# A change to a kernel

A Trainium2 kernel in raw Bass. Each change is traced through the code before it is run; then its result is given, and at the end why.

## The inputs

From the reference program:

~~~python
D_MODEL = 1024
BATCH = 1
SEQ = 512
DEPTH = 1
ATT_GROUPS = ((128, 1), (512, 4), (2048, 16))
N_ATT_GROUPS = 3
ATT_HEADS_PER_GROUP = 4
ATT_HEAD_DIM = 128
N_ATT_HEADS = N_ATT_GROUPS * ATT_HEADS_PER_GROUP
ATT_GROUP_WIDTH = ATT_HEADS_PER_GROUP * ATT_HEAD_DIM
ATT_BLOCK = 128
ML_HEADS = 8
ML_QK_DIM = 64
ML_V_DIM = 128
ML_QK_WIDTH = ML_HEADS * ML_QK_DIM
ML_V_WIDTH = ML_HEADS * ML_V_DIM
ML_CHUNK = 64
CONV_WIDTH = 4
D_FF = 4 * D_MODEL
N_BUCKETS = 32
MAX_DISTANCE = 2048
N_BRANCHES = 2
EPS = 1e-6
IN_SPLITS = (
    N_ATT_GROUPS * ATT_GROUP_WIDTH,
    N_ATT_GROUPS * ATT_GROUP_WIDTH,
    N_ATT_GROUPS * ATT_GROUP_WIDTH,
    ML_QK_WIDTH,
    ML_QK_WIDTH,
    ML_V_WIDTH,
    ML_V_WIDTH,
    ML_HEADS,
    ML_HEADS,
    N_BRANCHES * D_MODEL,
)
D_IN = sum(IN_SPLITS)
kernel_name = 'hybrid_dilated_attn_mlstm_block'
_drawn_inputs = setup_inputs
def setup_inputs(seed: int = 0) -> dict:
    key = jax.random.key(seed)
    ks = jax.random.split(key, 20)
    f32 = jnp.float32
    def w(k, shape, fan_in, gain=1.0):
        return jax.random.normal(k, shape, f32) * (gain * fan_in ** -0.5)
    def gain_vec(k, shape):
        return 1.0 + 0.02 * jax.random.normal(k, shape, f32)
    gate_bias_offset = jnp.stack([jnp.zeros((ML_HEADS,), f32),
                                  jnp.linspace(3.0, 6.0, ML_HEADS, dtype=f32)])
    return {
        'x': jax.random.normal(ks[0], (BATCH, SEQ, D_MODEL), f32),
        'c': jax.random.normal(ks[1], (BATCH, D_MODEL), f32),
        'w_ada': w(ks[2], (DEPTH, D_MODEL, 6 * D_MODEL), D_MODEL, 0.5),
        'b_ada': 0.02 * jax.random.normal(ks[3], (DEPTH, 6 * D_MODEL), f32),
        'norm1_g': gain_vec(ks[4], (DEPTH, D_MODEL)),
        'norm2_g': gain_vec(ks[5], (DEPTH, D_MODEL)),
        'w_in': w(ks[6], (DEPTH, D_MODEL, D_IN), D_MODEL),
        'b_if': gate_bias_offset + 0.1 * jax.random.normal(ks[7], (DEPTH, 2, ML_HEADS), f32),
        'conv_w': w(ks[8], (DEPTH, CONV_WIDTH, 2 * ML_QK_WIDTH), CONV_WIDTH),
        'conv_b': 0.02 * jax.random.normal(ks[9], (DEPTH, 2 * ML_QK_WIDTH), f32),
        'q_norm_g': gain_vec(ks[10], (DEPTH, ATT_HEAD_DIM)),
        'k_norm_g': gain_vec(ks[11], (DEPTH, ATT_HEAD_DIM)),
        'rel_bias': 0.5 * jax.random.normal(ks[12], (N_BUCKETS, N_ATT_HEADS), f32),
        'mlstm_norm_g': gain_vec(ks[13], (DEPTH, ML_V_WIDTH)),
        'w_att_out': w(ks[14], (DEPTH, ATT_GROUP_WIDTH, D_MODEL), ATT_GROUP_WIDTH),
        'w_ml_out': w(ks[15], (DEPTH, ML_V_WIDTH, D_MODEL), ML_V_WIDTH),
        'w_out': w(ks[16], (DEPTH, D_MODEL, D_MODEL), D_MODEL),
        'w_ff1': w(ks[17], (DEPTH, D_MODEL, D_FF), D_MODEL),
        'w_ff2': w(ks[18], (DEPTH, D_FF, D_MODEL), D_FF),
    }
def setup_inputs(seed=0):
    import zlib
    import numpy as np
    out = dict(_drawn_inputs(seed))
    spreads = {}
    factors = {'norm1_g': 8.0,
     'norm2_g': 6.129,
     'conv_b': 64.0,
     'q_norm_g': 8.0,
     'k_norm_g': 8.0,
     'rel_bias': 4.803,
     'mlstm_norm_g': 38.786}
    for name, (base, spread) in spreads.items():
        noise = np.random.default_rng([zlib.crc32(name.encode()), seed]).standard_normal(out[name].shape)
        drawn = base * np.exp(spread * noise) if base else spread * noise
        out[name] = __import__('jax').numpy.asarray(drawn.astype(out[name].dtype))
    for name, factor in factors.items():
        out[name] = (out[name] * factor).astype(out[name].dtype)
    return out
~~~

## The kernel

This version passes the check below. Parts that the changes do not touch are left out, as marked.

~~~python
from contextlib import ExitStack
import math
import numpy as np
import concourse.bass as bass
from concourse import mybir
ALU = mybir.AluOpType
ACT = mybir.ActivationFunctionType
AX = mybir.AxisListType
F32 = mybir.dt.float32
F32R = mybir.dt.float32r
P = 128
KB = 1024
SEQ = 512
D = 1024
DC = D // P
TT = SEQ // P
D_FF = 4 * D
NBUCK = 32
MAXDIST = 2048
GROUPS = ((128, 1), (512, 4), (2048, 16))
NG = 3
AH = 4
DH = 128
MLH = 8
DK = 64
DV = 128
TAPS = 4
EPS = 1e-6
NEG = -1e30
C_AQ, C_AK, C_AV = 0, NG * AH * DH, 2 * NG * AH * DH
C_MQ = 3 * NG * AH * DH
C_MV = C_MQ + 2 * MLH * DK
C_MO = C_MV + MLH * DV
C_MI = C_MO + MLH * DV
C_MF = C_MI + MLH
C_GA = C_MF + MLH
C_GB = C_GA + D
TW = (3 * P - 1, 2 * P - 1, 2 * P - 1)
TO = (0, TW[0], TW[0] + TW[1])
TSUM = sum(TW)
U_CONV = 0
U_MO = 8
U_MV = 16
U_ATT = 24
U_YML = 60
U_YATT = 76
U_OUT = 92
U_FF = 100
N_UNITS = 164
RING = 4
WARM = 6
def bucket_of(dist):
    exact = NBUCK // 2
    d = np.maximum(dist, exact).astype(np.float32)
    large = exact + (np.log(d / np.float32(exact)) / np.float32(math.log(MAXDIST / exact))
                     * np.float32(NBUCK - exact)).astype(np.int32)
    return np.where(dist < exact, dist, np.minimum(large, NBUCK - 1))
def bucket_one_hot():
    m = np.zeros((NBUCK + 1, TSUM), np.float32)
    for g, (window, dil) in enumerate(GROUPS):
        for x in range(TW[g]):
            delta = (2 * P - 1 if g == 0 else P - 1) - x
            if 0 <= delta <= window // dil:
                m[int(bucket_of(np.array(delta * dil))), TO[g] + x] = 1.0
            else:
                m[NBUCK, TO[g] + x] = NEG
    return m
def block_kernel(nc, x, c, w_ada, b_ada, norm1_g, norm2_g, w_in, b_if, conv_w, conv_b, q_norm_g, k_norm_g,
# ... lines 69 to 71 left out
    def at(name, kb, shape, dt=F32):
        off = base + int(kb * KB)
        assert off + 4 * int(np.prod(shape[1:])) <= limit, name
        return nc.alloc_sbuf_tensor_at(name, shape, dt, offset=off)
    xT = at("xT", 0, [P, DC, SEQ])
# ... lines 77 to 79 left out
    uhi = at("uhi", 64, [P, DC, SEQ], F32R)
    ulo = at("ulo", 80, [P, DC, SEQ], F32R)
# ... lines 82 to 88 left out
    rows = at("rows", 120.5, [P, 3, SEQ])
# ... lines 90 to 99 left out
    n1rs = at("n1rs", 192, [P, SEQ])
    adabuf = at("adabuf", 160, [P, 3, 2 * D])
    adabuf3 = at("adabuf3", 104, [P, 3, 2 * D])
    ada3 = at("ada3", 96, [P, 2 * D])
    mqk = at("mqk", 128, [P, DC, SEQ])
    mo = at("mo", 144, [P, DC, SEQ])
    cpad = at("cpad", 184, [P, 2, SEQ + TAPS - 1])
    cacc = at("cacc", 188.0625, [P, 2, SEQ])
    csig = at("csig", 192.0625, [P, SEQ])
    csum = at("csum", 184, [MLH, SEQ])
    frow = at("frow", 156, [NG * AH, TSUM])
    negM = at("negM", 194.125, [32 + MLH, SEQ], F32R)
    EW = (0, 512, 896, 1152, 1280)
    expd = at("expd", 160, [P, TT, SEQ])
    dcl = at("dcl", 168, [P, TT, P])
    wts = at("wts", 170, [P, 2, EW[4]])
    vext = at("vext", 180, [P, 2, TT, DV + 1])
    mvT = at("mvT", 184.125, [P, SEQ])
    hn = at("hn", 186.125, [P, TT, DV])
# ... lines 119 to 158 left out
    CO = 204.25
    ident = at("ident", CO, [P, P])
    ones = at("ones", CO + 0.5, [P, P])
# ... lines 162 to 181 left out
    N_VEC = 114
    ps = nc.alloc_psum_tensor("ps", [P, 8, 512], F32)
    f_dram = nc.dram_tensor("toeplitz_rows", (NG * AH, TSUM), F32)
    with ExitStack() as ctx:
        def sem(name):
            return ctx.enter_context(nc.semaphore(name))
# ... lines 188 to 202 left out
        lf_a, lf_b, rows_ok, eT_t, eT_ok = (sem("lf_abs"), sem("lf_log"), sem("rows_ready"), sem("e_transposed"),
                                            sem("e_columns"))
        em_ok = sem("exp_neg_m")
        fr_mm, fr_sb, flip_mm, bias_ok = sem("frow_product"), sem("frow_sbuf"), sem("bias_flipped"), sem("bias_ready")
        cv_acc, cv_sig, mqk_ok, mo_ok = sem("conv_sum"), sem("conv_sigmoid"), sem("mqk_ready"), sem("mo_ready")
        mv_t, vx_ok = sem("mv_transposed"), sem("v_ready")
        st_hi, st_lo, pad_ok = sem("stack_hi"), sem("stack_lo"), sem("pad_zeroed")
# ... lines 210 to 231 left out
            def cols_of(w, c0, kc=DC, r0=0):
                return w[r0:r0 + kc * P, c0:c0 + P].rearrange("(k p) n -> p k n", p=P), kc
# ... lines 234 to 255 left out
        def kchunks(u):
            return AH if U_YATT <= u < U_OUT and (u - U_YATT) % 2 else DC
        def taken(eng, u):
            eng.wait_ge(bank_read[u % 2], u // 2 + 1)
# ... lines 260 to 262 left out
        def _(sp):
            sp.dma_start(crow[0:DC, :], c.rearrange("b (a p) -> (b a) p", p=P)).then_inc(c_in, 16)
            sp.dma_start(xtok[:], x[0].rearrange("(t p) d -> p t d", p=P)).then_inc(x_in, 16)
            def ada(i):
                if i >= 3:
                    sp.wait_ge(ada_acc, i - 2)
                g, k = divmod(i, 8)
                dst = adabuf if i < 16 else adabuf3
                sp.dma_start(dst[:, i % 3, :], w_ada[0, k * P:(k + 1) * P, 2 * D * g:2 * D * (g + 1)]).then_inc(
                    ada_in[i % 3], 16)
            def weights(u):
                if u >= RING:
                    sp.wait_ge(w_lo, u - RING + 1)
                src, kc = slab(u)
                sp.dma_start(wraw[:, u % RING, 0:kc, :], src).then_inc(w_in_sem[u % RING], 16)
            for i in range(8):
                ada(i)
                if i == 2:
# ... lines 281 to 283 left out
                    sp.dma_start(ifraw[:, :, 32:32 + MLH],
                                 w_in2[:, C_MF:C_MF + MLH].rearrange("(k p) n -> p k n", p=P)).then_inc(if_in, 16)
            for u in range(RING):
                weights(u)
# ... lines 288 to 310 left out
        def _(pool):
# ... lines 312 to 322 left out
            def low(u):
                pool.wait_ge(w_hi, u + 1)
                kc, s = kchunks(u), u % RING
                nc.gpsimd.tensor_tensor(wlo[:, s, 0:kc, :], wraw[:, s, 0:kc, :], whi[:, s, 0:kc, :].bitcast(F32),
                                        ALU.subtract).then_inc(w_lo, 1)
            pool.wait_ge(x_rs, 1)
            for d in range(DC):
                nc.gpsimd.tensor_tensor(xn[:, d, :], xT[:, d, :], n1rs[:], ALU.mult).then_inc(xn_ok, 1)
                if d == 5:
                    low(0)
            def mask(h):
                pool.wait_ge(ex_dg, h + 1)
                nc.gpsimd.affine_select(out=diagonal, in_=diagonal, compare_op=ALU.is_ge, fill=0.0, base=0,
                                        pattern=[[0, TT], [1, P]], channel_multiplier=-1).then_inc(ex_msk, 1)
# ... lines 337 to 346 left out
        def _(act):
            count = [0]
            def link(ins):
                count[0] += 1
                ins.then_inc(act_step, 1)
                act.wait_ge(act_step, count[0])
            def high(u):
                act.wait_ge(w_in_sem[u % RING], 16 * (u // RING + 1))
                if u >= RING:
                    act.wait_ge(unit_done, u - RING + 1)
                kc, s = kchunks(u), u % RING
                nc.scalar.copy(whi[:, s, 0:kc, :], wraw[:, s, 0:kc, :]).then_inc(w_hi, 1)
            G = lambda u: ps[:, u % 2, :]
            def rows_of(a, r0, n):
                act.dma_start(vrows[r0:r0 + n, :], a).then_inc(vec_in, 16)
# ... lines 362 to 371 left out
            act.dma_start(relb[0:NBUCK, :], rel_bias).then_inc(oh_in, 16)
            act.dma_start(bif[0:MLH, :], b_if[0, 0:1, :].rearrange("a h -> h a")).then_inc(bif_in, 16)
            act.dma_start(bif[32:32 + MLH, :], b_if[0, 1:2, :].rearrange("a h -> h a")).then_inc(bif_in, 16)
            nc.scalar.preload_act_table_set("natural_log_exp_and_others")
            act.wait_ge(c_t, 1)
            nc.scalar.activation(scE, ps[:, 7, 0:DC], ACT.Exp, scale=-1.0).then_inc(silu_e, 1)
            for d in range(DC):
                act.wait_ge(x_t, d + 1)
# ... lines 380 to 387 left out
            link(nc.scalar.activation(n1rs[:], ps[:, 6, :], ACT.Ln, scale=1.0 / D, bias=small[:, 109:110]))
            nc.scalar.activation(n1rs[:], n1rs[:], ACT.Exp, scale=-0.5).then_inc(x_rs, 1)
            act.wait_ge(vec_t, 1)
            nc.scalar.copy(cols[:, 0:N_VEC], ps[:, 4, 0:N_VEC]).then_inc(vec_c, 1)
# ... lines 392 to 394 left out
            for u in range(RING - 1):
                high(u)
            act.wait_ge(ada_ok, 1)
            for d in range(DC):
                act.wait_ge(xn_ok, d + 1)
                nc.scalar.activation(uhi[:, d, :], xn[:, d, :], ACT.Identity, scale=a1[:, d:d + 1],
                                     bias=sh1[:, d:d + 1]).then_inc(u_hi, 1)
                if d == 1:
                    high(RING - 1)
            act.wait_ge(lf_a, 1)
            link(nc.scalar.activation(rows[32:40, 1, :], rows[32:40, 1, :], ACT.Exp, scale=-1.0))
            nc.scalar.activation(rows[32:40, 1, :], rows[32:40, 1, :], ACT.Ln, bias=1.0).then_inc(lf_b, 1)
            def after(u):
                act.wait_ge(unit_done, u + 1)
                if u + RING < N_UNITS:
                    high(u + RING)
            for u in range(U_CONV, U_MO):
                after(u)
                if u >= 2:
                    act.wait_ge(cv_acc, u - 1)
                else:
                    act.wait_ge(pad_ok, 1)
                nc.scalar.copy(cpad[:, u % 2, TAPS - 1:], G(u)).then_inc(bank_read[u % 2], 1)
                act.wait_ge(cv_acc, u + 1)
                if u >= 1:
                    act.wait_ge(mqk_ok, u)
                nc.scalar.activation(csig[:], cacc[:, u % 2, :], ACT.Sigmoid).then_inc(cv_sig, 1)
            def m_stack(h):
                own, other = (slice(DK * b, DK * b + DK) for b in (h % 2, 1 - h % 2))
                act.wait_ge(mqk_ok, 5 + h // 2)
                if h >= 2:
                    act.wait_ge(ms_mm, 4 * (h - 1))
                nc.scalar.copy(kst[h % 2][own, :], mqk[own, 4 + h // 2, :])
                nc.scalar.copy(qst[h % 2][own, :], mqk[own, h // 2, :])
                nc.scalar.copy(qsw[h % 2][other, :], mqk[own, h // 2, :]).then_inc(st_hi, 1)
            for u in range(U_MO, U_MV):
# ... lines 431 to 433 left out
                if u == U_MO:
                    act.wait_ge(bias_ok, 1)
                nc.scalar.activation(mo[:, u - U_MO, :], G(u), ACT.Sigmoid).then_inc(bank_read[u % 2], 1)
            nc.scalar.preload_act_table_set("natural_log_exp_and_others")
            act.wait_ge(eT_ok, 1)
            nc.scalar.activation(emT, eT[:, 1], ACT.Exp).then_inc(em_ok, 1)
            def m_exp(h):
                if h >= 1:
                    act.wait_ge(wt_ok, 4 * h)
                act.wait_ge(dc_ok, h + 1)
                nc.scalar.activation(diagonal, dcl[:], ACT.Exp).then_inc(ex_dg, 1)
                for j in range(TT - 1):
                    last = nc.scalar.activation(expd[:, j, (j + 1) * P:], ps[:, 5, (j + 1) * P:SEQ], ACT.Exp,
                                                bias=eT[:, 0, j, h:h + 1])
                last.then_inc(ex_ok, 1)
            def m_high(h):
                act.wait_ge(hg_ok, h + 1)
                nc.scalar.copy(hhi[:, h, :], hg[:]).then_inc(h_hi, 1)
            def m_norm(h):
                act.wait_ge(nq_ok, h + 1)
                for i in range(TT):
                    last = nc.scalar.activation(hn[:, i, :], ps[:, 6 + i // 2, (i % 2) * 256:(i % 2) * 256 + DV],
                                                ACT.Square, accum_out=ss[:, i:i + 1])
                last.then_inc(nsq, 1)
                act.wait_ge(nrr, h + 1)
                link(nc.scalar.activation(nv, nv, ACT.Ln, scale=1.0 / DV, bias=small[:, 109:110]))
                nc.scalar.activation(nv, nv, ACT.Exp, scale=-0.5).then_inc(nrs, 1)
            for h in range(MLH):
                u = U_MV + h
                after(u)
                if h >= 1:
                    act.wait_ge(mv_t, h)
                nc.scalar.copy(mvT[:], G(u)).then_inc(bank_read[u % 2], 1)
                m_exp(h)
                if h >= 2:
                    m_high(h - 2)
                if h >= 1:
                    m_norm(h - 1)
                if h < MLH - 1:
                    m_stack(h + 1)
            def exps(j):
                g = j % NG
                h = j // NG
                act.wait_ge(mx_ok, j + 1)
                for t in range(TT):
                    lo = P if g == 0 and t == 0 else 0
                    w = 2 * P if g == 0 else P
                    last = nc.scalar.activation(prob[:, t, lo:w], sbias[:, t, lo:w], ACT.Exp,
                                                bias=stats[:, 0, g, t, h:h + 1], accum_out=stats[:, 1, g, t, h:h + 1])
                last.then_inc(pr_ok, 1)
            def o_copy(j):
                g, h = j % NG, j // NG
                dil = GROUPS[g][1]
                act.wait_ge(pv_mm, j + 1)
                nc.scalar.copy(outT[:, j, :].rearrange("p (s r) -> p s r", r=dil),
                               ps[:, 7, :].rearrange("p (r s) -> p s r", r=dil)).then_inc(o_ok, 1)
            def rstd(n):
                act.wait_ge(qk_ss, n + 1)
                if n >= 2:
                    act.wait_ge(qk_n, n - 1)
                link(nc.scalar.activation(rsb[:, n % 2, :], ps[:, 6, :], ACT.Ln, scale=1.0 / DH, bias=small[:, 109:110]))
                nc.scalar.activation(rsb[:, n % 2, :], rsb[:, n % 2, :], ACT.Exp, scale=-0.5).then_inc(qk_rs, 1)
            for s in range(36):
                u = U_ATT + s
# ... lines 498 to 520 left out
            for t in range(16):
# ... lines 522 to 529 left out
                if t == 5:
                    act.wait_ge(md_ok, 1)
                    nc.scalar.activation(mrow[:], mrow[:], ACT.Exp).then_inc(me_ok, 1)
                if part == 0:
                    if n >= 1:
                        taken(act, u - 1)
                    nc.scalar.activation(gsig[:], G(u), ACT.Sigmoid).then_inc(bank_read[u % 2], 1)
                if t >= 9 and t % 2 == 1:
                    h = (t - 9) // 2
                    act.wait_ge(att_f, h + 1)
                    nc.scalar.copy(ahi[:, h, :], mtmp[:, 0, :]).then_inc(a_hi, 1)
            for t in range(16):
# ... lines 542 to 544 left out
                if part == 0:
                    taken(act, u - 1)
                    nc.scalar.activation(gsig[:], G(u), ACT.Sigmoid).then_inc(bank_read[u % 2], 1)
                else:
                    act.wait_ge(y_ok, n + 1)
                    nc.scalar.copy(yhi[:, n, :], ybuf[:, n % 2, :]).then_inc(y_hi, 1)
            nc.scalar.preload_act_table_set("natural_log_exp_and_others")
            for n in range(DC):
# ... lines 553 to 556 left out
                dst = sq2[:, n % 2, :] if n else sqacc[:]
                nc.scalar.activation(dst, xT[:, n, :], ACT.Square).then_inc(s2_ok, 1)
            act.wait_ge(s2_mm, 1)
            link(nc.scalar.activation(rs2[:], ps[:, 6, :], ACT.Ln, scale=1.0 / D, bias=small[:, 109:110]))
            nc.scalar.activation(rs2[:], rs2[:], ACT.Exp, scale=-0.5).then_inc(r2_ok, 1)
            for d in range(DC):
                act.wait_ge((v_f, v_g)[d % 2], d // 2 + 1)
                nc.scalar.activation(uhi[:, d, :], xa[:, d, :], ACT.Identity, bias=sh2[:, d:d + 1]).then_inc(v_hi, 1)
            for q in range(4):
                for j in range(8):
# ... lines 567 to 587 left out
        def _(dve):
            count = [0]
            V = nc.vector
            def link(ins):
                count[0] += 1
                ins.then_inc(dve_step, 1)
                dve.wait_ge(dve_step, count[0])
            G = lambda u: ps[:, u % 2, :]
            V.memset(relb[32:33, :], 1.0).then_inc(if_zero, 1)
            V.memset(ifraw[:], 0.0).then_inc(if_zero, 1)
            V.memset(ones[:], 1.0).then_inc(consts, 1)
            V.memset(selr[:].bitcast(F32), 0.0)
            dve.wait_ge(consts, 1)
# ... lines 601 to 611 left out
            def ada(i):
                dve.wait_ge(ada_in[i % 3], 16 * (i // 3 + 1))
                if i >= 1:
                    dve.wait_ge(ada_acc, i)
                g, k = divmod(i, 8)
                dst = (ada1, ada2, ada3)[g][:]
                src = (adabuf, adabuf, adabuf3)[g][:, i % 3, :]
                if k == 0:
                    V.tensor_scalar(dst, src, sc[:, k:k + 1], None, ALU.mult).then_inc(ada_acc, 1)
                else:
                    V.scalar_tensor_tensor(out=dst, in0=src, scalar=sc[:, k:k + 1], in1=dst,
                                           op0=ALU.mult, op1=ALU.add).then_inc(ada_acc, 1)
# ... lines 624 to 633 left out
            for d in range(DC):
                dve.wait_ge(xn_ok, d + 1)
                if d >= 2:
                    dve.wait_ge(u_lo, d - 1)
                link(V.tensor_scalar(n1t[:, d % 2, :], xn[:, d, :], a1[:, d:d + 1], sh1[:, d:d + 1], ALU.mult,
                                     ALU.add))
                dve.wait_ge(u_hi, d + 1)
                V.tensor_tensor(ulo[:, d, :], n1t[:, d % 2, :], uhi[:, d, :].bitcast(F32), ALU.subtract).then_inc(
                    u_lo, 1)
            dve.wait_ge(if_mm, 1)
            dve.wait_ge(bif_in, 32)
            z, az = rows[32:40, 0, :], rows[32:40, 1, :]
            link(V.tensor_scalar(z, ps[32:40, 2, :], bif[32:40, :], None, ALU.add))
            V.scalar_tensor_tensor(out=az, in0=z, scalar=-1.0, in1=z, op0=ALU.mult, op1=ALU.max).then_inc(lf_a, 1)
            link(V.tensor_scalar(rows[0:8, 0, :], ps[0:8, 2, :], bif[0:8, :], None, ALU.add))
            link(V.tensor_scalar(z, z, 0.0, None, ALU.min))
            dve.wait_ge(lf_b, 1)
            link(V.tensor_tensor(rows[0:8, 1, :], z, az, ALU.subtract))
            link(V.memset(rows[0:8, 2, :], 1.0))
            link(V.tensor_tensor_scan(csum[:], rows[0:8, 2, :], rows[0:8, 1, :], 0.0, ALU.mult, ALU.add))
            link(V.tensor_tensor(rows[0:8, 0, :], rows[0:8, 0, :], csum[:], ALU.subtract))
            link(V.tensor_tensor_scan(rows[0:8, 1, :], rows[0:8, 2, :], rows[0:8, 0, :], 0.0, ALU.mult, ALU.max))
            link(V.scalar_tensor_tensor(out=rows[0:8, 2, :], in0=csum[:], scalar=-1.0, in1=rows[0:8, 1, :],
                                        op0=ALU.mult, op1=ALU.subtract))
            link(V.memset(negM[:].bitcast(F32), 0.0))
            link(V.tensor_scalar(negM[0:MLH, :], rows[0:8, 1, :], -1.0, None, ALU.mult))
            V.scalar_tensor_tensor(out=negM[32:32 + MLH, :], in0=rows[0:8, 1, :], scalar=-1.0,
                                   in1=negM[0:MLH, :].bitcast(F32), op0=ALU.mult, op1=ALU.subtract).then_inc(rows_ok, 1)
            V.memset(cpad[:, :, 0:TAPS - 1], 0.0).then_inc(pad_ok, 1)
            dve.wait_ge(pad_ok, 1)
            def silu_mul(u):
                dve.wait_ge(cv_sig, u + 1)
                V.scalar_tensor_tensor(out=mqk[:, u, :], in0=cacc[:, u % 2, :], scalar=1.0 if u < 4 else DK ** -0.5,
                                       in1=csig[:], op0=ALU.mult, op1=ALU.mult).then_inc(mqk_ok, 1)
            for u in range(U_CONV, U_MO):
                taken(dve, u)
                cw = lambda t: cols[:, K_CW + DC * t + u:K_CW + DC * t + u + 1]
                link(V.tensor_scalar(cacc[:, u % 2, :], cpad[:, u % 2, TAPS - 1:], cw(TAPS - 1),
                                     cols[:, K_CB + u:K_CB + u + 1], ALU.mult, ALU.add))
                for t in range(TAPS - 1):
                    ins = V.scalar_tensor_tensor(out=cacc[:, u % 2, :], in0=cpad[:, u % 2, t:t + SEQ], scalar=cw(t),
                                                 in1=cacc[:, u % 2, :], op0=ALU.mult, op1=ALU.add)
                    if t < TAPS - 2:
                        link(ins)
                ins.then_inc(cv_acc, 1)
                if u >= 1:
                    silu_mul(u - 1)
# ... lines 681 to 700 left out
            def m_gate(h):
                dve.wait_ge(ht_mm, h + 1)
                if h >= 1:
                    dve.wait_ge(h_hi, h)
                    dve.wait_ge(h_lo, h)
                V.scalar_tensor_tensor(out=hg[:], in0=ps[:, 4, :], scalar=cols[:, K_MG + h:K_MG + h + 1],
                                       in1=mo[:, h, :], op0=ALU.mult, op1=ALU.mult).then_inc(hg_ok, 1)
            def m_low(h):
                dve.wait_ge(hg_ok, h + 1)
                dve.wait_ge(h_hi, h + 1)
                V.tensor_tensor(hlo[:, h, :], hg[:], hhi[:, h, :].bitcast(F32), ALU.subtract).then_inc(h_lo, 1)
            def m_stack(h):
                own, other = (slice(DK * b, DK * b + DK) for b in (h % 2, 1 - h % 2))
                dve.wait_ge(st_hi, h + 1)
                k, q = mqk[own, 4 + h // 2, :], mqk[own, h // 2, :]
                V.tensor_tensor(kst[h % 2][other, :], k, kst[h % 2][own, :].bitcast(F32), ALU.subtract)
                V.tensor_tensor(qst[h % 2][other, :], q, qst[h % 2][own, :].bitcast(F32), ALU.subtract)
                V.tensor_tensor(qsw[h % 2][own, :], q, qst[h % 2][own, :].bitcast(F32), ALU.subtract).then_inc(st_lo, 1)
            def m_clamp(h):
                dve.wait_ge(bc_mm, h + 1)
                if h >= 1:
                    dve.wait_ge(ex_dg, h)
                for j in range(TT):
                    last = V.tensor_scalar(dcl[:, j, :], ps[:, 5, j * P:(j + 1) * P], eT[:, 0, j, h:h + 1], 0.0,
                                           ALU.add, ALU.min)
                last.then_inc(dc_ok, 1)
            def m_weights(h, j):
                bank, c0 = ((2, 0), (3, 0), (2, 0), (3, 384))[j]
                w = SEQ - j * P
                dve.wait_ge(ms_mm, 4 * h + (1, 3, 4, 3)[j])
                dve.wait_ge(ex_msk, h + 1)
                dve.wait_ge(ex_ok, h + 1)
                if h >= 2:
                    dve.wait_ge(num_mm, h - 1)
                V.tensor_tensor(wts[:, h % 2, EW[j]:EW[j + 1]], ps[:, bank, c0:c0 + w],
                                expd[:, j, j * P:], ALU.mult).then_inc(wt_ok, 1)
            def m_vext(h):
                dve.wait_ge(mv_t, h + 1)
                if h >= 2:
                    dve.wait_ge(num_mm, h - 1)
                V.tensor_copy(vext[:, h % 2, :, 0:DV], ps[:, 4, :].rearrange("p (t d) -> p t d", t=TT)).then_inc(vx_ok, 1)
            num = ps[:, 6:8, :].rearrange("p b (i w) -> p (b i) w", w=256)
            def m_norm(h):
                dve.wait_ge(num_mm, h + 1)
                V.tensor_copy(nq, num[:, :, DV]).then_inc(nq_ok, 1)
                dve.wait_ge(nq_ok, h + 1)
                link(V.scalar_tensor_tensor(out=nd, in0=nq, scalar=-1.0, in1=nq, op0=ALU.mult, op1=ALU.max))
                dve.wait_ge(em_ok, 1)
                link(V.tensor_tensor(nd, nd, emT[:, :, h], ALU.max))
                link(V.reciprocal(nr, nd))
                link(V.tensor_tensor(nd, nr, nr, ALU.mult))
                dve.wait_ge(nsq, h + 1)
                V.tensor_tensor(nv, ss, nd, ALU.mult).then_inc(nrr, 1)
                dve.wait_ge(nrs, h + 1)
                link(V.tensor_tensor(nf, nr, nv, ALU.mult))
                V.tensor_tensor(hn[:], num[:, :, 0:DV], nf.unsqueeze(2).to_broadcast([P, TT, DV]), ALU.mult).then_inc(
                    hn_ok, 1)
            m_stack(0)
            for h in range(MLH):
                if h >= 2:
                    m_gate(h - 2)
                m_clamp(h)
                m_weights(h, 0)
                m_weights(h, 1)
                m_weights(h, 3)
                m_vext(h)
                m_weights(h, 2)
                if h >= 2:
                    m_low(h - 2)
                if h >= 1:
                    m_norm(h - 1)
                if h < MLH - 1:
                    m_stack(h + 1)
            def scores(j):
                g, h = j % NG, j // NG
                dve.wait_ge(sc_mm, j + 1)
                if j >= 1:
                    dve.wait_ge(pr_ok, j)
                if g == 0:
                    S = ps[:, 2:4, :].rearrange("p b (i w) -> p (b i) w", w=2 * P)
                    V.tensor_tensor(sbias[:, 0, P:], S[:, 0, P:], bias0[:, h, P:], ALU.add)
                    link(V.tensor_tensor(sbias[:, 1:], S[:, 1:], bias0[:, h:h + 1, :].to_broadcast([P, 3, 2 * P]),
                                         ALU.add))
                    V.tensor_reduce(mx[:, 0:1], sbias[:, 0, P:], AX.X, ALU.max)
                    link(V.tensor_reduce(mx[:, 1:4], sbias[:, 1:], AX.X, ALU.max))
                else:
                    S = ps[:, 2, :].rearrange("p (i w) -> p i w", w=P)
                    b = (bias1 if g == 1 else bias2)[:, h:h + 1, :]
                    link(V.tensor_tensor(sbias[:, :, 0:P], S, b.to_broadcast([P, TT, P]), ALU.add))
                    link(V.tensor_reduce(mx, sbias[:, :, 0:P], AX.X, ALU.max))
                V.tensor_scalar(stats[:, 0, g, :, h], mx, -1.0, None, ALU.mult).then_inc(mx_ok, 1)
            def normed(n):
                j, part = divmod(n, 2)
                dil = GROUPS[j % NG][1]
                dve.wait_ge(qk_rs, n + 1)
                if j >= 1:
                    dve.wait_ge(sc_mm, j)
                dst, gain = ((qn, qgs), (kn, cols[:, K_KG:K_KG + 1]))[part]
                view = lambda a: a.rearrange("p (s r) -> p s r", r=dil)
                V.scalar_tensor_tensor(out=dst[:].rearrange("p (r s) -> p s r", r=dil), in0=view(qf[:, part, :]),
                                       scalar=gain, in1=view(rsb[:, part, :]), op0=ALU.mult, op1=ALU.mult).then_inc(
                    qk_n, 1)
            def sq_low(n):
                u = U_ATT + 3 * (n // 2) + n % 2
                taken(dve, u)
                if n >= 1:
                    dve.wait_ge(qk_ss, n)
                link(V.tensor_tensor(sqf[:], qf[:, n % 2, :], qf[:, n % 2, :], ALU.mult))
                V.tensor_tensor(sqlo[:], sqf[:], sqhi[:, n % 2, :].bitcast(F32), ALU.subtract).then_inc(sq_lo, 1)
                dve.wait_ge(sq_lo, n + 1)
            def v_copy(j):
                u = U_ATT + 3 * j + 2
                dil = GROUPS[j % NG][1]
                dve.wait_ge(unit_done, u + 1)
                if j >= 1:
                    dve.wait_ge(vt_mm, j)
                V.tensor_copy(vTp[:].rearrange("p (r s) -> p s r", r=dil),
                              G(u).rearrange("p (s r) -> p s r", r=dil)).then_inc(bank_read[u % 2], 1)
            def v_tok(j):
                dve.wait_ge(vt_mm, j + 1)
                if j >= 2:
                    dve.wait_ge(pv_mm, j - 1)
                V.tensor_copy(vtok[:, j % 2], ps[:, 4, :].rearrange("p (t d) -> p t d", t=TT)).then_inc(vt_ok, 1)
            def p_copy(j):
                n = 7 if j % NG == 0 else 4
                dve.wait_ge(pt_mm, j + 1)
                if j >= 1:
                    dve.wait_ge(pv_mm, j)
                V.tensor_copy(probT[:, 0:n, :],
                              ps[:, 4:6, :].rearrange("p b (i w) -> p (b i) w", w=P)[:, 0:n]).then_inc(pt_ok, 1)
# ... lines 831 to 852 left out
            def turn(g):
                dil = GROUPS[g][1]
                dve.wait_ge(st_mm, g + 1)
                for dst, b in ((mrow, 2 + 2 * g), (lrow, 3 + 2 * g)):
                    last = V.tensor_copy(dst[:, g, :].rearrange("p (s r) -> p s r", r=dil),
                                         ps[0:AH, b, :].rearrange("p (r s) -> p s r", r=dil))
                last.then_inc(st_ok, 1)
            def weigh_exponents():
                dve.wait_ge(st_ok, NG)
                link(V.tensor_tensor(mtop[:], mrow[:, 0], mrow[:, 1], ALU.min))
                link(V.tensor_tensor(mtop[:], mtop[:], mrow[:, 2], ALU.min))
                V.tensor_tensor(mrow[:], mtop[:].unsqueeze(1).to_broadcast([AH, NG, SEQ]), mrow[:], ALU.subtract).then_inc(
                    md_ok, 1)
            def weigh_sum():
                dve.wait_ge(me_ok, 1)
                link(V.tensor_tensor(lrow[:], lrow[:], mrow[:], ALU.mult))
                link(V.tensor_tensor(mtop[:], lrow[:, 0], lrow[:, 1], ALU.add))
                link(V.tensor_tensor(mtop[:], mtop[:], lrow[:, 2], ALU.add))
                link(V.reciprocal(mrec[:], mtop[:]))
            def weigh_norm():
                link(V.tensor_tensor(mrow[:], mrow[:], mrec[:].unsqueeze(1).to_broadcast([AH, NG, SEQ]), ALU.mult))
                link(V.memset(mrr[:].bitcast(F32), 0.0))
                link(V.tensor_copy(mrr[0:AH], mrow[:]))
                V.tensor_tensor(mrr[32:32 + AH], mrow[:], mrr[0:AH].bitcast(F32), ALU.subtract).then_inc(mw_ok, 1)
# ... lines 877 to 936 left out
            for n in range(DC):
# ... lines 938 to 941 left out
                taken(dve, u)
                V.tensor_scalar(xa[:, n, :], xT[:, n, :], a2[:, n:n + 1], None, ALU.mult).then_inc(xa_ok, 1)
                if 1 <= n < DC - 1:
                    dve.wait_ge(s2_ok, n + 1)
# ... lines 946 to 948 left out
            for d in range(DC + 2):
                if d < DC and d % 2 == 0:
                    V.tensor_tensor(xa[:, d, :], xa[:, d, :], rs2[:], ALU.mult).then_inc(v_f, 1)
                if d >= 2:
                    k = d - 2
                    dve.wait_ge(v_hi, k + 1)
                    V.scalar_tensor_tensor(out=ulo[:, k, :], in0=xa[:, k, :], scalar=sh2[:, k:k + 1],
                                           in1=uhi[:, k, :].bitcast(F32), op0=ALU.add, op1=ALU.subtract).then_inc(
                        v_lo, 1)
            for q in range(4):
# ... lines 959 to 974 left out
        def _(pe):
            T = nc.tensor
# ... lines 977 to 981 left out
            for d in range(DC):
# ... lines 983 to 987 left out
                if d >= 1:
                    pe.wait_ge(x_sq, d)
                    T.matmul(ps[:, 6, :], ones[:], n1sq[:, (d - 1) % 2, :], start=d == 1, stop=False).then_inc(x_ss, 1)
            pe.wait_ge(x_sq, DC)
            T.matmul(ps[:, 6, :], ones[:], n1sq[:, (DC - 1) % 2, :], start=False, stop=True).then_inc(x_ss, 1)
            pe.wait_ge(vec_in, 16 * 8)
            T.transpose(ps[:, 4, 0:N_VEC], vrows[0:N_VEC, :], ident[0:N_VEC, 0:N_VEC]).then_inc(vec_t, 1)
            pe.wait_ge(oh_in, 32)
            pe.wait_ge(vec_c, 1)
            T.matmul(ps[0:NG * AH, 5, :], relb[:], onehot[:, 0:512], start=True, stop=True)
            T.matmul(ps[0:NG * AH, 4, 0:TSUM - 512], relb[:], onehot[:, 512:TSUM], start=True, stop=True).then_inc(
                fr_mm, 1)
            for i in range(WARM):
                T.matmul(ps[:, 3, :], ones[:], xT[:, 0, :], start=True, stop=True)
            pe.wait_ge(ada_acc, 8)
            for i in range(16):
                last = T.matmul(ps[:, 7, i:i + 1], ada1[:, i * P:(i + 1) * P], ones[:, 0:1], start=True, stop=True)
            last.then_inc(ada_t, 1)
            pe.wait_ge(if_lo, 1)
            for k in range(DC):
                pe.wait_ge(u_lo, k + 1)
                for bank, hi, lo, done in ((2, ifhi[:, k, :], iflo[:, k, :], if_mm),
                                           (0, whi[:, 0, k, :], wlo[:, 0, k, :], unit_done),
                                           (1, whi[:, 1, k, :], wlo[:, 1, k, :], unit_done)):
                    if k == 0 and bank < 2:
                        pe.wait_ge(w_lo, bank + 1)
                    T.matmul(ps[:, bank, :], hi, uhi[:, k, :], start=k == 0, stop=False)
                    T.matmul(ps[:, bank, :], hi, ulo[:, k, :], start=False, stop=False)
                    last = T.matmul(ps[:, bank, :], lo, uhi[:, k, :], start=False, stop=k == DC - 1)
                    if k == DC - 1:
                        last.then_inc(done, 1)
            def unit(u, mhi, mlo, ready=None):
                pe.wait_ge(w_lo, u + 1)
                if u >= 2:
                    taken(pe, u - 2)
                kc, s, b = kchunks(u), u % RING, u % 2
                for k in range(kc):
                    if ready is not None:
                        pe.wait_ge(ready[0], ready[1] + k + 1)
                    T.matmul(ps[:, b, :], whi[:, s, k, :], mhi[:, k, :], start=k == 0, stop=False)
                    T.matmul(ps[:, b, :], whi[:, s, k, :], mlo[:, k, :], start=False, stop=False)
                    last = T.matmul(ps[:, b, :], wlo[:, s, k, :], mhi[:, k, :], start=False, stop=k == kc - 1)
                last.then_inc(unit_done, 1)
            for u in range(U_CONV + 2, U_MV):
                unit(u, uhi, ulo)
                if u == 3:
                    pe.wait_ge(rows_ok, 1)
                    for a, r in ((0, 0), (1, 2)):
                        for t in range(TT):
                            last = T.transpose(ps[:, 3, 32 * a + 8 * t:32 * a + 8 * t + 8],
                                               rows[0:8, r, t * P:(t + 1) * P], ident[0:8, 0:8])
                    last.then_inc(eT_t, 1)
                if u == 7:
# ... lines 1041 to 1050 left out
                    last.then_inc(flip_mm, 1)
            def m_scores(h, j):
                bank, c0 = ((2, 0), (3, 0), (2, 0), (3, 384))[j]
                w = SEQ - j * P
                if j == 2:
                    pe.wait_ge(wt_ok, 4 * h + 1)
                k = kst[h % 2][:, j * P:(j + 1) * P]
                T.matmul(ps[:, bank, c0:c0 + w], k, qst[h % 2][:, j * P:], start=True, stop=False)
                T.matmul(ps[:, bank, c0:c0 + w], k, qsw[h % 2][:, j * P:], start=False, stop=True).then_inc(ms_mm, 1)
            def m_turn(h):
                pe.wait_ge(hn_ok, h + 1)
                for t in range(TT):
                    last = T.transpose(ps[:, 4, t * P:(t + 1) * P], hn[:, t, :], ident[:])
                last.then_inc(ht_mm, 1)
            def m_num(h):
                pe.wait_ge(wt_ok, 4 * (h + 1))
                pe.wait_ge(vx_ok, h + 1)
                if h >= 1:
                    pe.wait_ge(hn_ok, h)
                for i in range(TT):
                    for j in range(i + 1):
                        c0 = EW[j] + (i - j) * P
                        last = T.matmul(ps[:, 6 + i // 2, (i % 2) * 256:(i % 2) * 256 + DV + 1], wts[:, h % 2, c0:c0 + P],
                                        vext[:, h % 2, j, :], start=j == 0, stop=j == i)
                last.then_inc(num_mm, 1)
            for h in range(MLH):
                unit(U_MV + h, uhi, ulo)
                if h == 0:
                    pe.wait_ge(ada_acc, 16)
                    for i in range(16):
                        last = T.matmul(ps[:, 7, 16 + i:17 + i], ada2[:, i * P:(i + 1) * P], ones[:, 0:1], start=True,
                                        stop=True)
                    last.then_inc(ada_t, 1)
                    pe.wait_ge(bias_ok, 1)
                    pe.wait_ge(ada_ok, 2)
                else:
# ... lines 1087 to 1090 left out
                T.matmul(ps[:, 5, :], selr[:, h:h + 1].to_broadcast([32 + MLH, P]), negM[:], start=True,
                         stop=True).then_inc(bc_mm, 1)
                pe.wait_ge(st_lo, h + 1)
                m_scores(h, 0)
# ... lines 1095 to 1097 left out
                    pe.wait_ge(hg_ok, h - 1)
                if h >= 1:
                    pe.wait_ge(vx_ok, h)
                taken(pe, U_MV + h)
                for t in range(TT):
                    last = T.transpose(ps[:, 4, t * P:(t + 1) * P], mvT[:, t * P:(t + 1) * P], ident[:])
                last.then_inc(mv_t, 1)
                if h >= 1:
                    m_num(h - 1)
                m_scores(h, 2)
            def v_turn(j):
                taken(pe, U_ATT + 3 * j + 2)
                if j >= 1:
                    pe.wait_ge(pt_ok, j)
                for t in range(TT):
                    last = T.transpose(ps[:, 4, t * P:(t + 1) * P], vTp[:, t * P:(t + 1) * P], ident[:])
                last.then_inc(vt_mm, 1)
            def scores(j):
                pe.wait_ge(qk_n, 2 * (j + 1))
                if j >= 1:
                    pe.wait_ge(mx_ok, j)
                for t in range(TT):
                    q = qn[:, t * P:(t + 1) * P]
                    if j % NG == 0:
                        lo = P if t == 0 else 0
                        o = ps[:, 2 + t // 2, (t % 2) * 256 + lo:(t % 2) * 256 + 256]
                        last = T.matmul(o, q, kn[:, t * P - P + lo:(t + 1) * P], start=True, stop=True)
                    else:
                        last = T.matmul(ps[:, 2, t * P:(t + 1) * P], q, kn[:, t * P:(t + 1) * P], start=True, stop=True)
                last.then_inc(sc_mm, 1)
            def p_turn(j):
                pe.wait_ge(pr_ok, j + 1)
                pe.wait_ge(vt_ok, j + 1)
                slot = 0
                for t in range(TT):
                    for half in ((0, 1) if j % NG == 0 and t else (1,)):
                        c0 = half * P if j % NG == 0 else 0
                        last = T.transpose(ps[:, 4 + slot // 4, (slot % 4) * P:(slot % 4 + 1) * P],
                                           prob[:, t, c0:c0 + P], ident[:])
                        slot += 1
                last.then_inc(pt_mm, 1)
            def p_v(j):
                pe.wait_ge(pt_ok, j + 1)
                if j >= 1:
                    pe.wait_ge(o_ok, j)
                for t in range(TT):
                    o = ps[:, 7, t * P:(t + 1) * P]
                    if j % NG == 0 and t:
                        T.matmul(o, vtok[:, j % 2, t - 1], probT[:, 2 * t - 1], start=True, stop=False)
                        last = T.matmul(o, vtok[:, j % 2, t], probT[:, 2 * t], start=False, stop=True)
                    else:
                        last = T.matmul(o, vtok[:, j % 2, t], probT[:, t if j % NG else 0], start=True, stop=True)
                last.then_inc(pv_mm, 1)
            def sumsq(n):
                taken(pe, U_ATT + 3 * (n // 2) + n % 2)
                if n >= 1:
                    pe.wait_ge(qk_rs, n)
                else:
                    pe.wait_ge(hn_ok, MLH)
                pe.wait_ge(sq_lo, n + 1)
                T.matmul(ps[:, 6, :], onesr[:], sqhi[:, n % 2, :], start=True, stop=False)
                T.matmul(ps[:, 6, :], onesr[:], sqlo[:], start=False, stop=True).then_inc(qk_ss, 1)
            for s in range(36):
                j, part = divmod(s, 3)
                unit(U_ATT + s, uhi, ulo)
                if s == 0:
                    m_turn(6)
                    m_num(7)
                if s == 1:
                    pe.wait_ge(hg_ok, 7)
                    m_turn(7)
                if part == 0 and j >= 1:
                    if j == 1:
                        pe.wait_ge(hg_ok, 8)
# ... lines 1172 to 1227 left out
            pe.wait_ge(s2_ok, DC)
            T.matmul(ps[:, 6, :], ones[:], sq2[:, (DC - 1) % 2, :], start=False, stop=True).then_inc(s2_mm, 1)
            def x_turn(n):
                taken(pe, U_FF + 56 + n)
                if n >= 2:
                    pe.wait_ge(xo_ok, n - 1)
                for t in range(TT):
                    last = T.transpose(ps[:, 4 + n % 2, t * P:(t + 1) * P], xT[:, n, t * P:(t + 1) * P], ident[:])
                last.then_inc(xo_mm, 1)
# ... lines 1237 to 1244 left out
_INS = ['x', 'c', 'w_ada', 'b_ada', 'norm1_g', 'norm2_g', 'w_in', 'b_if', 'conv_w', 'conv_b', 'q_norm_g', 'k_norm_g',
        'rel_bias', 'mlstm_norm_g', 'w_att_out', 'w_ml_out', 'w_out', 'w_ff1', 'w_ff2']
_OUTS = [((1, SEQ, D), 'float32')]
def kernel(**inputs):
# ... lines 1249 to 1254 left out
    data = [(name, _np.ascontiguousarray(inputs[name])) for name in _INS] + [("one_hot", bucket_one_hot())]
    for name, a in data:
        arrays[f"in_{name}_dram"] = a
        args.append(nc.dram_tensor(f"in_{name}_dram", a.shape, _mybir.dt.from_np(a.dtype), kind="ExternalInput").ap())
    for i, (shape, dtype) in enumerate(_OUTS):
        dt = _mybir.dt.from_np(_np.dtype(dtype))
        args.append(nc.dram_tensor(f"out_{i}_dram", shape, dt, kind="ExternalOutput").ap())
# ... lines 1262 to 1266 left out
~~~

## The check

Each version is built for the chip and then run in the instruction-level simulator with its race detector on. The run must end, and the outputs must be finite and agree with the reference within bounds. A version can fail by a data race, a semaphore race, a deadlock, NaN or inf, wrong values, a read of memory that it has not written, or a refusal by the build. The simulator fills memory that was never written with NaN and refuses most reads of bytes that still belong to an earlier tile.

## Change 1, to the kernel above

~~~diff
--- before.py
+++ after.py
@@ -49,6 +49,7 @@
 N_UNITS = 164
 RING = 4
 WARM = 6
+WARM2 = 3
 def bucket_of(dist):
     exact = NBUCK // 2
     d = np.maximum(dist, exact).astype(np.float32)
@@ -401,13 +402,15 @@
                                      bias=sh1[:, d:d + 1]).then_inc(u_hi, 1)
                 if d == 1:
                     high(RING - 1)
-            act.wait_ge(lf_a, 1)
-            link(nc.scalar.activation(rows[32:40, 1, :], rows[32:40, 1, :], ACT.Exp, scale=-1.0))
-            nc.scalar.activation(rows[32:40, 1, :], rows[32:40, 1, :], ACT.Ln, bias=1.0).then_inc(lf_b, 1)
             def after(u):
                 act.wait_ge(unit_done, u + 1)
                 if u + RING < N_UNITS:
                     high(u + RING)
+            def conv_sigmoid(u):
+                act.wait_ge(cv_acc, u + 1)
+                if u >= 1:
+                    act.wait_ge(mqk_ok, u)
+                nc.scalar.activation(csig[:], cacc[:, u % 2, :], ACT.Sigmoid).then_inc(cv_sig, 1)
             for u in range(U_CONV, U_MO):
                 after(u)
                 if u >= 2:
@@ -415,10 +418,13 @@
                 else:
                     act.wait_ge(pad_ok, 1)
                 nc.scalar.copy(cpad[:, u % 2, TAPS - 1:], G(u)).then_inc(bank_read[u % 2], 1)
-                act.wait_ge(cv_acc, u + 1)
+                if u == 1:
+                    act.wait_ge(lf_a, 1)
+                    link(nc.scalar.activation(rows[32:40, 1, :], rows[32:40, 1, :], ACT.Exp, scale=-1.0))
+                    nc.scalar.activation(rows[32:40, 1, :], rows[32:40, 1, :], ACT.Ln, bias=1.0).then_inc(lf_b, 1)
                 if u >= 1:
-                    act.wait_ge(mqk_ok, u)
-                nc.scalar.activation(csig[:], cacc[:, u % 2, :], ACT.Sigmoid).then_inc(cv_sig, 1)
+                    conv_sigmoid(u - 1)
+            conv_sigmoid(U_MO - 1)
             def m_stack(h):
                 own, other = (slice(DK * b, DK * b + DK) for b in (h % 2, 1 - h % 2))
                 act.wait_ge(mqk_ok, 5 + h // 2)
@@ -465,12 +471,12 @@
                     act.wait_ge(mv_t, h)
                 nc.scalar.copy(mvT[:], G(u)).then_inc(bank_read[u % 2], 1)
                 m_exp(h)
+                if h < MLH - 1:
+                    m_stack(h + 1)
                 if h >= 2:
                     m_high(h - 2)
                 if h >= 1:
                     m_norm(h - 1)
-                if h < MLH - 1:
-                    m_stack(h + 1)
             def exps(j):
                 g = j % NG
                 h = j // NG
@@ -640,6 +646,8 @@
                 dve.wait_ge(u_hi, d + 1)
                 V.tensor_tensor(ulo[:, d, :], n1t[:, d % 2, :], uhi[:, d, :].bitcast(F32), ALU.subtract).then_inc(
                     u_lo, 1)
+            V.memset(cpad[:, :, 0:TAPS - 1], 0.0).then_inc(pad_ok, 1)
+            dve.wait_ge(pad_ok, 1)
             dve.wait_ge(if_mm, 1)
             dve.wait_ge(bif_in, 32)
             z, az = rows[32:40, 0, :], rows[32:40, 1, :]
@@ -659,8 +667,6 @@
             link(V.tensor_scalar(negM[0:MLH, :], rows[0:8, 1, :], -1.0, None, ALU.mult))
             V.scalar_tensor_tensor(out=negM[32:32 + MLH, :], in0=rows[0:8, 1, :], scalar=-1.0,
                                    in1=negM[0:MLH, :].bitcast(F32), op0=ALU.mult, op1=ALU.subtract).then_inc(rows_ok, 1)
-            V.memset(cpad[:, :, 0:TAPS - 1], 0.0).then_inc(pad_ok, 1)
-            dve.wait_ge(pad_ok, 1)
             def silu_mul(u):
                 dve.wait_ge(cv_sig, u + 1)
                 V.scalar_tensor_tensor(out=mqk[:, u, :], in0=cacc[:, u % 2, :], scalar=1.0 if u < 4 else DK ** -0.5,
@@ -764,13 +770,13 @@
                 m_weights(h, 1)
                 m_weights(h, 3)
                 m_vext(h)
-                m_weights(h, 2)
                 if h >= 2:
                     m_low(h - 2)
+                if h < MLH - 1:
+                    m_stack(h + 1)
                 if h >= 1:
                     m_norm(h - 1)
-                if h < MLH - 1:
-                    m_stack(h + 1)
+                m_weights(h, 2)
             def scores(j):
                 g, h = j % NG, j // NG
                 dve.wait_ge(sc_mm, j + 1)
@@ -1003,6 +1009,8 @@
             for i in range(16):
                 last = T.matmul(ps[:, 7, i:i + 1], ada1[:, i * P:(i + 1) * P], ones[:, 0:1], start=True, stop=True)
             last.then_inc(ada_t, 1)
+            for i in range(WARM2):
+                T.matmul(ps[:, 3, :], ones[:], xT[:, 0, :], start=True, stop=True)
             pe.wait_ge(if_lo, 1)
             for k in range(DC):
                 pe.wait_ge(u_lo, k + 1)
@@ -1016,7 +1024,7 @@
                     last = T.matmul(ps[:, bank, :], lo, uhi[:, k, :], start=False, stop=k == DC - 1)
                     if k == DC - 1:
                         last.then_inc(done, 1)
-            def unit(u, mhi, mlo, ready=None):
+            def unit(u, mhi, mlo, ready=None, amid=None):
                 pe.wait_ge(w_lo, u + 1)
                 if u >= 2:
                     taken(pe, u - 2)
@@ -1027,6 +1035,8 @@
                     T.matmul(ps[:, b, :], whi[:, s, k, :], mhi[:, k, :], start=k == 0, stop=False)
                     T.matmul(ps[:, b, :], whi[:, s, k, :], mlo[:, k, :], start=False, stop=False)
                     last = T.matmul(ps[:, b, :], wlo[:, s, k, :], mhi[:, k, :], start=False, stop=k == kc - 1)
+                    if amid and k == 2:
+                        amid()
                 last.then_inc(unit_done, 1)
             for u in range(U_CONV + 2, U_MV):
                 unit(u, uhi, ulo)
@@ -1074,7 +1084,7 @@
                                         vext[:, h % 2, j, :], start=j == 0, stop=j == i)
                 last.then_inc(num_mm, 1)
             for h in range(MLH):
-                unit(U_MV + h, uhi, ulo)
+                unit(U_MV + h, uhi, ulo, amid=(lambda: m_scores(h - 1, 2)) if h else None)
                 if h == 0:
                     pe.wait_ge(ada_acc, 16)
                     for i in range(16):
@@ -1104,7 +1114,6 @@
                 last.then_inc(mv_t, 1)
                 if h >= 1:
                     m_num(h - 1)
-                m_scores(h, 2)
             def v_turn(j):
                 taken(pe, U_ATT + 3 * j + 2)
                 if j >= 1:
@@ -1159,7 +1168,7 @@
                 T.matmul(ps[:, 6, :], onesr[:], sqlo[:], start=False, stop=True).then_inc(qk_ss, 1)
             for s in range(36):
                 j, part = divmod(s, 3)
-                unit(U_ATT + s, uhi, ulo)
+                unit(U_ATT + s, uhi, ulo, amid=(lambda: m_scores(MLH - 1, 2)) if s == 0 else None)
                 if s == 0:
                     m_turn(6)
                     m_num(7)
~~~

### Trace

1. Diff in order.
- `WARM2 = 3` is new.
- ACT: the `lf_a` / Exp / Ln / `lf_b` block moves from before the conv loop to inside trip u=1, after the `cpad` copy. `conv_sigmoid(u)` now runs one trip late.
- ACT m-loop: `m_stack(h+1)` moves before `m_high` and `m_norm`.
- DVE: the `cpad` pad memset and `pad_ok` move before the gate-row computation (`rows`, `csum`, `negM`).
- DVE m-loop: `m_stack(h+1)` moves before `m_norm(h-1)`, and `m_weights(h, 2)` goes last.
- PE: three warm matmuls into bank 3. `unit` gains `amid`, and `m_scores(h-1, 2)` (bank 2; `ms_mm`) runs inside the next unit, for h=7 inside unit U_ATT.

2. Warm matmuls. They write `ps[:, 3, :]` with `ones` and `xT[:, 0, :]`, both read already by the first WARM loop. The next printed bank 3 use is the transposes at u == 3, on PE too. This closes by PE program order.

3. ACT conv loop. Trip 0: `unit_done` ≥ 1, `pad_ok` ≥ 1, copy to slot 0, no sigmoid. Trip 1: `unit_done` ≥ 2, copy to slot 1, `lf_a` ≥ 1, Exp, Ln, `lf_b`, then `conv_sigmoid(0)` with `cv_acc` ≥ 1. Trip 2: the copy waits `cv_acc` ≥ 1, then `conv_sigmoid(1)` waits `cv_acc` ≥ 2 and `mqk_ok` ≥ 1. The DVE does sum(0), sum(1), `silu_mul(0)`, sum(2), `silu_mul(1)`. Sum(1) needs only copy 1, and `silu_mul(0)` needs `cv_sig` 1. The last call, `conv_sigmoid(7)`, waits `cv_acc` ≥ 8 and `mqk_ok` ≥ 7. Could `lf_b` form a cycle? `lf_a` needs `if_mm`, from the PE loop that also ends units 0 and 1, with no need of ACT copies. No cycle there.

4. Moved pad memset: who else uses those bytes? `cpad = at("cpad", 184, [P, 2, SEQ + TAPS - 1])`: 515 floats per slot, 2060 bytes, so slot 0 covers bytes 188416 to 190476 and slot 1 runs to 192536. `csum = at("csum", 184, [MLH, SEQ])`: 2048 bytes from 188416 to 190464, on partitions 0 to 7. So `csum` lies wholly on slot 0, elements 0 to 511, of partitions 0 to 7. The diff changes neither address.

5. Before the change, the memset followed `rows_ok` on the DVE, after the last reader of `csum` (the `scalar_tensor_tensor` into `rows[0:8, 2, :]`). `pad_ok` gated ACT copy 0, so it followed the death of `csum`. Now `pad_ok` rises right after the `u_lo` loop. Does another wait still hold copy 0 behind the scans? Trip 0 waits only for `unit_done`, `high(4)`'s waits and `pad_ok`; none needs `rows_ok`.

6. Is it a race or a fixed order? DVE writes `csum` in `tensor_tensor_scan(csum[:], ...)`, after `dve.wait_ge(lf_b, 1)`. `lf_b` rises on the Ln, which ACT issues after copies 0 and 1. The Trainium skill states ScalarE is strict FIFO, and the Ln also sits behind a linked Exp. Thus copy 0 lands, then the scan overwrites it, on every schedule. DVE later reads slot 0 under its own queue with links between. The accesses are ordered, in the harmful direction.

7. Consequence for u = 0. `cpad[0:8, 0, 0:3]`, zeroed early, now holds `csum[:, 0:3]`; elements 3 to 511, which held G(0) columns 0 to 508, hold `csum[:, 3:512]`; only 512 to 514 survive. The four tap operations read `cpad[:, 0, t:t + SEQ]`, so nearly all 512 positions of channels 0 to 7 are convolved from the cumulative log forget gates. These are finite and negative, growing along the sequence. `mqk[0:8, 0, :]` is therefore wrong: 8 of 64 query dimensions of head 0. It enters `qst[0]` and `qsw[0]` through `m_stack(0)`, then the scores of head 0. Slot 1 starts at 190476, past the end of `csum`, so u=1 is intact; u=2 rewrites slot 0 after `cv_acc` ≥ 1, so u=2 is intact too.

8. Would the error be hidden? Head 0's weights multiply the values directly, and `mlstm_norm_g` is scaled by 38.786. One head's scores change in an eighth of their terms at all rows, with inputs of another scale. The RMS norm rescales a head but does not restore its direction. Nothing yields NaN: Sigmoid and products of finite numbers stay finite. The difference should exceed a reasonable bound.

9. Reordered m-loop, cycles. At h = 3, `m_norm(2)` waits `num_mm` ≥ 3, from PE `m_num(2)`, which needs `wt_ok` ≥ 12, set by DVE trip 2's end. That last increment needs `ms_mm` ≥ 12, from `m_scores(2, 2)` inside unit U_MV + 3, whose own wait is `wt_ok` ≥ 9. ACT `m_stack(4)` waits `ms_mm` ≥ 12, the same event. At the end, `m_scores(7, 2)` in unit U_ATT gives 32, before `m_num(7)` waits `wt_ok` ≥ 32. At h = 0 no `amid` runs. No circular wait appears in the printed lines.

10. Bank 2: `m_scores(h, 0)` overwrites what `m_weights(h-1, 2)` reads. Printed `st_lo` ≥ h + 1 used to follow that read; now `m_stack(h)` precedes it. A `wt_ok` wait may stand in the left-out lines 1087 to 1090, partly left out: kernel. This remains undecided.

11. SBUF reuse in the m-loop: `m_exp(h)` overwrites `expd` only after `wt_ok` ≥ 4h, which includes the moved `m_weights(h-1, 2)`. `wts` slots keep `num_mm` ≥ h - 1. `kst`/`qst` slots are rewritten after `ms_mm` ≥ 4(h-1) for the stack being built, covering the delayed score. Those hold.

12. Weighing: the `csum` overwrite of `cpad` slot 0 is certain on every schedule and ordered, so it should surface as finite wrong values rather than as a race. The bank 2 question is only possible and depends on unseen lines. The forecast is wrong values.

Verdict before the run: it gives wrong values (chance of passing: 4 in 100).

### Result

The version read memory that it had not written, or went out of bounds.

~~~text
RuntimeError: Attempt to read data for sbuf tensor cpad_79 (id: 36) accessed memory that's potentially conflicting with
  - csum_82 (line 76, 
~~~

## Trying a fix

Steps 4 to 7 found it: the message's `cpad` read meets bytes of `csum`, both placed at 184. The message is cut after "line 76", inside `at`. `csum` needs bytes first reused behind its last read; step 10's bank 2 likewise needs `wt_ok`, unless a left-out line has it.

~~~diff
--- before.py
+++ after.py
@@ -108,5 +108,5 @@
     cacc = at("cacc", 188.0625, [P, 2, SEQ])
     csig = at("csig", 192.0625, [P, SEQ])
-    csum = at("csum", 184, [MLH, SEQ])
+    csum = at("csum", 188.0625, [MLH, SEQ])
     frow = at("frow", 156, [NG * AH, TSUM])
     negM = at("negM", 194.125, [32 + MLH, SEQ], F32R)
@@ -1102,4 +1102,6 @@
                          stop=True).then_inc(bc_mm, 1)
                 pe.wait_ge(st_lo, h + 1)
+                if h >= 1:
+                    pe.wait_ge(wt_ok, 4 * h)
                 m_scores(h, 0)
                 m_scores(h, 1)
~~~

`csum` now fills exactly slot 0 of `cacc`, which the DVE first writes after its last linked read of `csum`, so `cpad` stays intact. The `wt_ok` wait needs only `m_scores(h - 1, 2)`, issued inside the preceding unit, so it closes no cycle. Left-out tensors around 188 and under the earlier pad memset remain the main risk, but `lf_b` now follows both early copies. Passing is likely. Chance of passing: 86 in 100.

The patched version failed with a data race.

~~~text
RaceCondition: Single-core race (core 0)
WRITE(cacc_80) without proper synchronization with prior op READ(cacc_80) which is DVE instruction #63, but this WRITE is only synchronized with DVE instructions through #61.
Prior Instruction I-2589 : DVE TensorScalarPtr wait:S[conv_sigmoid]>=1 out=[dt.float32@mqk_77_set:[[4096, 128], [1, 512]]] in=[dt.float32@cacc_80_set:[[1024, 128], [1, 512]], 1, dt.float32@csig_81_set:[[512, 128], [1, 512]]] op0=AluOpType.mult reverse0=False op1=AluOpType.mult reverse1=False apply_transpose=False is_tensor_scalar_addr=False is_scalar_tensor_tensor=True is_tensor_tensor_scan=False negate_second_output=False  update:S[mqk_ready]++1
[cut]
~~~

### A second try, on top of the first

The first fault is gone; a race that it hid now shows. The message is cut, but its READ waits `conv_sigmoid` ≥ 1 and raises `mqk_ready`: `silu_mul(0)` on `cacc` slot 0. The WRITE is the first operation of sum(2) on that slot. Before the change, copy 2 followed the sigmoid of u = 1, which waited `mqk_ok` ≥ 1, so `bank_read` covered that read. Delayed by one trip, `conv_sigmoid(1)` follows copy 2, and that cover is lost. Each u from 2 to 7 repeats the slip. The DVE must wait `mqk_ok` ≥ u - 1 before sum(u); waiting there keeps the ACT order that the change set out to get. The `csig` and `cpad` slots keep their own `mqk_ok` and `cv_acc` waits.

~~~diff
--- before.py
+++ after.py
@@ -674,4 +674,6 @@
             for u in range(U_CONV, U_MO):
                 taken(dve, u)
+                if u >= 2:
+                    dve.wait_ge(mqk_ok, u - 1)
                 cw = lambda t: cols[:, K_CW + DC * t + u:K_CW + DC * t + u + 1]
                 link(V.tensor_scalar(cacc[:, u % 2, :], cpad[:, u % 2, TAPS - 1:], cw(TAPS - 1),
~~~

Before sum(u) the DVE has already issued `silu_mul(0)` to `silu_mul(u - 2)`, which makes u - 1 increments of `mqk_ok`, so the wait can be met and closes the race for all six trips. It adds no bytes and no cycle. The m-loop was not reached by the last run; its printed waits hold on recount, but a lost cover in left-out lines or later tiles could still show there. Chance of passing: 80 in 100.

The patched version passed the check.

The run confirms both moves together, not on a chip; the fault is cured and the delayed sigmoid kept. No run tested the `wt_ok` hunk alone: it guards against left-out lines. "fills exactly slot 0 of `cacc`" holds for partitions 0 to 7. "needs only `m_scores(h - 1, 2)`" is false: `wt_ok` ≥ 4h also needs `m_norm(h - 2)`, which ends in the preceding DVE trip. Another free address would also do for `csum`. The last patch orders a read before a later write on one engine with an in-order queue; its run shows that the detector asked for the wait, not that a chip would give other values without it.

## Why change 1 failed

The rule that decides the first run is the stated check's: most reads of bytes that another tensor has since taken are refused. Before the change, the pad memset came after `rows_ok`, so copy 0, held by `pad_ok`, followed the last use of `csum`.

The second run adds a rule: for two compute instructions the race detector does not accept queue order on one engine as the order between a read and a later overwrite. A semaphore wait must cover the read, directly or through another engine's waits, or an explicit drain must stand between the two.

A chip running the first failing version would convolve the cumulative gate logs into `mqk[0:8, 0, :]`, and into the first three positions of `mqk[0:8, u, :]` for u = 2, 4 and 6, so it would be harmed.

The trace in hindsight. Steps 4 to 6 reached the first cause with correct byte counts. Step 7's "so u=2 is intact too" is false: the copy at u = 2 rewrites only `cpad[:, u % 2, TAPS - 1:]`, and nothing zeroes the pads again, so `cpad[0:8, 0, 0:3]` keeps `csum[:, 0:3]` for u = 2, 4 and 6. For the same reason step 8's "One head's scores change" is false: u = 2 and u = 6 hold the queries and keys of head 4, so its scores change too. Step 12's "should surface as finite wrong values" went wrong, because the run was refused before any comparison. Step 8's "The difference should exceed a reasonable bound" was therefore never tested. Step 7 itself had the taps read `csum` bytes under the name `cpad`, which is what the stated check refuses.

Step 3 looked for cycles and missed the lost order on `cacc`. Copy u now follows `conv_sigmoid(u - 2)`, which waits `mqk_ok` ≥ u - 2, one short of what sum(u) needs. The first try missed it too, and its run shows that the detector reports this overwrite.

Step 10's bank 2 question stays open: the patched version adds a `wt_ok` wait there, and its pass does not tell whether the left-out lines already held one.

To carry over. When a change moves a memset or its semaphore earlier, compare the byte ranges of the buffers it releases with those of every buffer used between the old place and the new. If one named buffer is read after another wrote its bytes, and it was not itself written again in between, this checker refuses most such reads, before any values are compared. When a change delays a block that contains a wait, also recount which slot reuses relied on that wait through the signals that used to follow it.
